# A change to a kernel

A Trainium2 kernel in Tile. Each change is traced through the code before it is run; then its result is given, and at the end why.

## The reference

~~~python
import jax, jax.numpy as jnp
from jax import lax
import numpy as np
D_MODEL = 1024
BATCH = 1
SEQ = 2048
DEPTH = 1
GRID_W = 64
NA_HEADS = 8
NA_HEAD_DIM = 64
D_ATTN = NA_HEADS * NA_HEAD_DIM
NA_KH = 8
NA_KW = 16
Q_BLOCK_W = 16
K_BLOCK_W = 2 * NA_KW
N_COL_BLOCKS = GRID_W // Q_BLOCK_W
CONV_CH = 512
CONV_K = 31
D_FF = 2816
FFN_CONV_K = 3
D_IN = 3 * D_ATTN + 2 * CONV_CH + 2 * D_MODEL
EPS = 1e-6
NEG = -1e30
kernel_name = "hybrid_natten_conformer_convffn_block"
def _rmsnorm(x, g):
    xf = x.astype(jnp.float32)
    y = xf * lax.rsqrt(jnp.mean(xf * xf, axis=-1, keepdims=True) + EPS)
    return (y * g.astype(jnp.float32)).astype(x.dtype)
def _layernorm(x, g, b):
    xf = x.astype(jnp.float32)
    mu = jnp.mean(xf, axis=-1, keepdims=True)
    var = jnp.mean(jnp.square(xf - mu), axis=-1, keepdims=True)
    y = (xf - mu) * lax.rsqrt(var + EPS)
    return (y * g.astype(jnp.float32) + b.astype(jnp.float32)).astype(x.dtype)
def _dwconv_centred(x, w, b):
    k = w.shape[0]
    pad = k // 2
    y = lax.conv_general_dilated(
        x, w[:, None, :].astype(x.dtype), window_strides=(1,), padding=[(pad, pad)],
        dimension_numbers=("NWC", "WIO", "NWC"), feature_group_count=x.shape[-1])
    return y + b.astype(x.dtype)
def _neighbourhood_attention(q, k, v, rpb):
    bsz, s, h, dh = q.shape
    rows = s // GRID_W
    kh = min(NA_KH, rows)
    scale = NA_HEAD_DIM ** -0.5
    qg = q.reshape(bsz, rows, GRID_W, h, dh)
    kg = k.reshape(bsz, rows, GRID_W, h, dh)
    vg = v.reshape(bsz, rows, GRID_W, h, dh)
    col = jnp.arange(GRID_W)
    col_start = jnp.clip(col - NA_KW // 2, 0, GRID_W - NA_KW)
    blk_start = jnp.minimum(col_start[jnp.arange(N_COL_BLOCKS) * Q_BLOCK_W],
                            GRID_W - K_BLOCK_W)
    key_col = blk_start[:, None] + jnp.arange(K_BLOCK_W)
    q_col = col.reshape(N_COL_BLOCKS, Q_BLOCK_W)
    cs = col_start.reshape(N_COL_BLOCKS, Q_BLOCK_W)
    kc = key_col[:, None, :]
    in_win = (kc >= cs[..., None]) & (kc < cs[..., None] + NA_KW)
    col_off = jnp.clip(kc - q_col[..., None] + NA_KW - 1, 0, 2 * NA_KW - 2)
    rpb_col = rpb.astype(jnp.float32)[:, :, col_off]
    mask = in_win[None, None, :, :, None, :]
    def one_row(r):
        rs = jnp.clip(r - kh // 2, 0, rows - kh)
        q_r = lax.dynamic_index_in_dim(qg, r, axis=1, keepdims=False)
        q_r = q_r.reshape(bsz, N_COL_BLOCKS, Q_BLOCK_W, h, dh)
        k_r = lax.dynamic_slice_in_dim(kg, rs, kh, axis=1)[:, :, key_col]
        v_r = lax.dynamic_slice_in_dim(vg, rs, kh, axis=1)[:, :, key_col]
        row_off = rs + jnp.arange(kh) - r + NA_KH - 1
        bias = jnp.take(rpb_col, row_off, axis=1).transpose(0, 2, 3, 1, 4)
        sc = jnp.einsum("bnqhd,bknjhd->bhnqkj", q_r, k_r).astype(jnp.float32) * scale
        sc = jnp.where(mask, sc + bias[None], NEG)
        p = jax.nn.softmax(sc.reshape(bsz, h, N_COL_BLOCKS, Q_BLOCK_W, kh * K_BLOCK_W), axis=-1)
        p = p.reshape(sc.shape).astype(v.dtype)
        o = jnp.einsum("bhnqkj,bknjhd->bnqhd", p, v_r)
        return o.reshape(bsz, GRID_W, h * dh)
    out = lax.map(one_row, jnp.arange(rows))
    return out.transpose(1, 0, 2, 3).reshape(bsz, s, h * dh)
def setup_inputs(seed: int = 0) -> dict:
    key = jax.random.key(seed)
    ks = jax.random.split(key, 20)
    n = jax.random.normal
    f32 = jnp.float32
    L = DEPTH
    return {
        "x": n(ks[0], (BATCH, SEQ, D_MODEL), f32),
        "norm1_g": 1.0 + 0.05 * n(ks[1], (L, D_MODEL), f32),
        "w_in": n(ks[2], (L, D_MODEL, D_IN), f32) * D_MODEL ** -0.5,
        "b_in": 0.01 * n(ks[3], (L, D_IN), f32),
        "rpb": 0.1 * n(ks[4], (L, NA_HEADS, 2 * NA_KH - 1, 2 * NA_KW - 1), f32),
        "w_na_out": n(ks[5], (L, D_ATTN, D_MODEL), f32) * D_ATTN ** -0.5,
        "conv_dw_w": n(ks[6], (L, CONV_K, CONV_CH), f32) * CONV_K ** -0.5,
        "conv_dw_b": 0.01 * n(ks[7], (L, CONV_CH), f32),
        "conv_ln_g": 1.0 + 0.05 * n(ks[8], (L, CONV_CH), f32),
        "conv_ln_b": 0.01 * n(ks[9], (L, CONV_CH), f32),
        "w_conv_out": n(ks[10], (L, CONV_CH, D_MODEL), f32) * CONV_CH ** -0.5,
        "w_out": n(ks[11], (L, D_MODEL, D_MODEL), f32) * D_MODEL ** -0.5,
        "norm2_g": 1.0 + 0.05 * n(ks[12], (L, D_MODEL), f32),
        "w_up": n(ks[13], (L, D_MODEL, 2 * D_FF), f32) * D_MODEL ** -0.5,
        "ffn_dw_w": n(ks[14], (L, FFN_CONV_K, 2 * D_FF), f32) * FFN_CONV_K ** -0.5,
        "ffn_dw_b": 0.01 * n(ks[15], (L, 2 * D_FF), f32),
        "w_down": n(ks[16], (L, D_FF, D_MODEL), f32) * D_FF ** -0.5,
        "norm_f_g": 1.0 + 0.05 * n(ks[17], (D_MODEL,), f32),
    }
def reference(x, norm1_g, w_in, b_in, rpb, w_na_out, conv_dw_w, conv_dw_b, conv_ln_g,
              conv_ln_b, w_conv_out, w_out, norm2_g, w_up, ffn_dw_w, ffn_dw_b, w_down,
              norm_f_g):
    bsz, s, _ = x.shape
    splits = np.cumsum([D_ATTN, D_ATTN, D_ATTN, CONV_CH, CONV_CH, D_MODEL]).tolist()
    for l in range(DEPTH):
        h = _rmsnorm(x, norm1_g[l])
        z = h @ w_in[l] + b_in[l]
        q, k, v, c_a, c_b, g_a, g_b = jnp.split(z, splits, axis=-1)
        qh = q.reshape(bsz, s, NA_HEADS, NA_HEAD_DIM)
        kh = k.reshape(bsz, s, NA_HEADS, NA_HEAD_DIM)
        vh = v.reshape(bsz, s, NA_HEADS, NA_HEAD_DIM)
        br_a = _neighbourhood_attention(qh, kh, vh, rpb[l]) @ w_na_out[l]
        u = c_a * jax.nn.sigmoid(c_b)
        u = _dwconv_centred(u, conv_dw_w[l], conv_dw_b[l])
        u = jax.nn.silu(_layernorm(u, conv_ln_g[l], conv_ln_b[l]))
        br_b = u @ w_conv_out[l]
        merged = jax.nn.sigmoid(g_a) * br_a + jax.nn.sigmoid(g_b) * br_b
        x = x + merged @ w_out[l]
        h2 = _rmsnorm(x, norm2_g[l])
        up = _dwconv_centred(h2 @ w_up[l], ffn_dw_w[l], ffn_dw_b[l])
        gate, val = jnp.split(up, 2, axis=-1)
        x = x + (jax.nn.gelu(gate, approximate=False) * val) @ w_down[l]
    return _rmsnorm(x, norm_f_g)
_drawn_inputs = setup_inputs
def setup_inputs(seed=0):
    import zlib
    import numpy as np
    out = dict(_drawn_inputs(seed))
    spreads = {}
    factors = {'b_in': 8.0,
     'rpb': 7.15,
     'conv_dw_b': 8.0,
     'conv_ln_g': 2.821,
     'conv_ln_b': 8.0,
     'ffn_dw_b': 7.514}
    for name, (base, spread) in spreads.items():
        noise = np.random.default_rng([zlib.crc32(name.encode()), seed]).standard_normal(out[name].shape)
        drawn = base * np.exp(spread * noise) if base else spread * noise
        out[name] = __import__('jax').numpy.asarray(drawn.astype(out[name].dtype))
    for name, factor in factors.items():
        out[name] = (out[name] * factor).astype(out[name].dtype)
    return out
~~~

## The kernel

This version passes the check below. Parts that the changes do not touch are left out, as marked.

~~~python
import itertools
from contextlib import ExitStack
import numpy as np
import concourse.bacc as _bacc
import concourse.bass as bass
import concourse.tile as tile
from concourse import mybir
from concourse.bass_utils import run_bass_kernel_spmd as _run
from concourse.masks import make_identity
F32 = mybir.dt.float32
F32R = mybir.dt.float32r
BF16 = mybir.dt.bfloat16
# ... lines 13 to 15 left out
PSUM = bass.MemoryType.PSUM
DRAM = bass.MemoryType.DRAM
S = 2048
D = 1024
KC = D // 128
HALF = 1024
# ... lines 22 to 24 left out
FF = 2816
NF = FF // 128
EPS = 1e-6
NEG = -1e30
BIG = 3.0e38
COL_START = (0, 8, 24, 32)
# ... lines 31 to 33 left out
BANKS = (
# ... lines 35 to 37 left out
    ((6, ((2, 3), (3, 1))), (7, ((3, 2),))),
)
C_BIN, C_G1, C_G2, C_DWB, C_LNG, C_LNB, C_FFB = 0, 36, 44, 52, 56, 60, 64
# ... lines 41 to 53 stand in the diff
        for q in range(16):
            cs = min(max(16 * n + q - 8, 0), 48)
# ... lines 56 to 59 left out
class Block:
    def __init__(self, tc, ctx, a):
        self.tc, self.nc, self.ctx, self.a = tc, tc.nc, ctx, a
    def T(self, shape, dtype=F32, name="t"):
        tag = self.tags.get(name, "e")
        return self.tp.tile(shape, dtype, name=name, tag=tag, bufs=self.bufs[tag])
    def split(self, hi, lo, src):
        self.nc.scalar.activation(hi, src, AF.Copy)
        self.nc.vector.tensor_tensor(lo, src, hi.bitcast(F32), op=ALU.subtract)
    def split_weights(self, raw):
        wh = self.wp.tile([128, 8, 128], F32R, name="wh", tag="wh")
        wl = self.wp.tile([128, 8, 128], F32R, name="wl", tag="wl")
        self.split(wh, wl, raw)
        return wh, wl
    def raw(self, *shape):
        return self.wp.tile(list(shape) or [128, 8, 128], F32, name="wraw", tag="wraw", bufs=NRAW)
    def col(self, base, i):
        return self.cols[:, base + i : base + i + 1]
    def rsqrt(self, y, v, t):
        nc = self.nc
        nc.vector.tensor_scalar(y.bitcast(I32), v.bitcast(I32), 1, None, ALU.arith_shift_right)
        nc.vector.tensor_scalar(y.bitcast(I32), y.bitcast(I32), -1.0, float(0x5F3759DF), ALU.mult, ALU.add)
        nc.vector.tensor_scalar(v, v, -0.5, None, ALU.mult)
        for _ in range(3):
            if y.shape[-1] == 1:
                nc.vector.scalar_tensor_tensor(t, y, y, v, ALU.mult, ALU.mult)
            else:
                nc.vector.tensor_tensor(t, y, y, op=ALU.mult)
                nc.vector.tensor_tensor(t, t, v, op=ALU.mult)
            nc.vector.scalar_tensor_tensor(y, t, 1.5, y, ALU.add, ALU.mult)
    def rstd(self, ms, n):
        v, r, t = [self.sp.tile([128, 1], F32, name=x, tag=x) for x in ("v", "r", "rt")]
# ... lines 92 to 99 stand in the diff
    def constants(self):
        nc, a = self.nc, self.a
        cp = self.cp
        self.ident = cp.tile([128, 128], F32, name="ident")
# ... lines 104 to 108 left out
        self.ones = cp.tile([128, 128], F32R, name="ones")
        one = self.T([128, 128], name="one")
# ... lines 111 to 117 left out
            ps = self.pp.tile([128, 512], F32, name="pt", tag="pt")
# ... lines 119 to 138 left out
    def bias_tables(self):
        nc, a = self.nc, self.a
        self.bd = self.dp.tile([HEADS, 3, 128, 1280], F32, name="bd")
        pad = self.dp.tile([8, 15, 64], F32, name="rpad")
# ... lines 143 to 148 stand in the diff
        nc.sync.dma_start(pad.rearrange("h r c -> (h r) c"), z)
        for q in range(16):
# ... lines 151 to 163 stand in the diff
            )
            nc.vector.tensor_copy(e[:, 7:15], f[:, 3:11])
# ... lines 166 to 175 left out
        for n in (2, 1, 0):
            for qr in range(8):
# ... lines 178 to 184 left out
                    put(n, qr, 896, 12, ev, 7 - qr)
                else:
# ... lines 187 to 197 stand in the diff
            g = self.col(gcol, kc)
            nc.scalar.activation(hi, ps[:, :n], AF.Copy, scale=g)
            nc.vector.scalar_tensor_tensor(lo, ps[:, :n], g, hi.bitcast(F32), ALU.mult, ALU.subtract)
            yield
    def x_tiles(self, t0, n, tile):
        xs = [tile() for _ in range(n)]
        for i, x in enumerate(xs):
# ... lines 205 to 211 stand in the diff
        yield from self.transposed(xs, C_G1, lambda kc: [X[kc][:, o + c : o + c + w] for o in (0, 512)])
    def matmuls(self, w, X):
        wh, wl = w
        ps = self.pp.tile([128, 512], F32, name="mm", tag="mm")
        mm = self.nc.tensor.matmul
        for kc in range(KC):
# ... lines 218 to 224 left out
    def w_in(self, chunk):
        raw = self.raw()
        w = self.a["w_in"][0].rearrange("(k p) c -> p k c", p=128)
        self.nc.sync.dma_start(raw, w[:, :, chunk * 128 : chunk * 128 + 128])
        return self.split_weights(raw)
    def piece(self, chunk, w, X, t0):
# ... lines 231 to 237 stand in the diff
            for b in range(2):
                yield from self.piece(i, w, X[b], half * HALF + b * 512)
    def pair(self, i, j, X, half):
# ... lines 241 to 260 left out
        hi = self.T([128, 4, 128], F32R, name="qh")
        lo = self.T([128, 4, 128], F32R, name="ql")
# ... lines 263 to 270 left out
        hi = self.T([128, 512], F32R, name="kh")
        lo = self.T([128, 512], F32R, name="kl")
        nc.scalar.activation(hi, ps, AF.Identity, bias=b)
# ... lines 274 to 277 left out
    def end_v(self, chunk, ps, t0):
        nc = self.nc
        v = self.T([128, 512], name="vT")
        nc.scalar.activation(v, ps, AF.Identity, bias=self.col(C_BIN, chunk))
        def rest():
            pt = self.pp.tile([128, 512], F32, name="pt", tag="s")
# ... lines 284 to 286 left out
            for j in range(2):
# ... lines 288 to 291 left out
                t = t0 + j * 256
                c = (chunk - 8) * 256
                nc.sync.dma_start(
# ... lines 295 to 300 stand in the diff
        t = self.T([128, 512], name="sig")
        nc.scalar.activation(t, ps, AF.Tanh, scale=0.5, bias=self.bhalf[:, chunk : chunk + 1])
        nc.vector.tensor_scalar(t, t, 0.5, 0.5, ALU.mult, ALU.add)
# ... lines 304 to 313 left out
        nc.scalar.activation(t, ps, AF.Tanh, scale=0.5, bias=self.bhalf[:, chunk : chunk + 1])
        i = chunk - 20
        nc.sync.dma_start(self.gs[i // 8, (i % 8) * 128 : (i % 8) * 128 + 128, t0 : t0 + 512], t)
    def conv(self, t0, n):
        nc = self.nc
        lo, hi = max(t0 - 15, 0), min(t0 + n + 15, S)
        off = lo - (t0 - 15)
        for i in range(4):
# ... lines 322 to 328 left out
            acc = self.cvp.tile([128, n], F32, name="acc", tag="acc")
# ... lines 330 to 336 left out
            yield
    def channel_mean(self, hi, lo):
        ps = self.pp.tile([128, 512], F32, name="pt", tag="pt")
# ... lines 340 to 414 stand in the diff
        if n == 0:
            if h % 2 == 0:
                state["att"] = P.tile([128, S], F32, name="att", tag="att", bufs=1)
# ... lines 418 to 430 left out
        return dict(state, h=h, n=n, probs=[])
    def att_scores(self, u):
        nc, P = self.nc, self.atp
        kv = u["ks"].rearrange("p (r c) -> p r c", c=64)
        q, bias, st = u["q"], u["bias"], COL_START[u["n"]]
        for rt in range(4):
# ... lines 437 to 446 left out
                )
            b0, bw = BIAS_COLS[rt]
# ... lines 449 to 499 stand in the diff
        nc.vector.tensor_tensor(
            att[mine].rearrange("p (r c) -> p r c", c=64)[:, :, n * 16 : n * 16 + 16],
            ot[mine].rearrange("p (r c) -> p r c", c=16),
# ... lines 503 to 509 stand in the diff
                hi = self.T([128, 512], F32R, name="ah")
                lo = self.T([128, 512], F32R, name="al")
                self.split(hi, lo, att[:, qd * 512 : qd * 512 + 512])
                for s, x in ((0, hi), (1, lo)):
                    nc.sync.dma_start(self.at[ch, qd, s, :], x.bitcast(F32))
    def flush(self):
# ... lines 516 to 534 stand in the diff
            return [[pool.tile([128, w], F32R, name="act", tag="act") for _ in range(KC)] for _ in range(2)]
        def drain(*gens):
            for g in gens:
                for _ in g:
# ... lines 539 to 545 stand in the diff
                X0 = acts(xp, 1024)
                first = self.pair(16, 12, X0, 0)
                h0 = self.hT(X0[0], 0, xs[0])
# ... lines 549 to 552 left out
                self.mix(itertools.islice(first, 95), (chain(h0, self.hT(X0[1], 0, xs[1])), 6 * MM_US))
                for _ in first:
                    pass
# ... lines 556 to 597 stand in the diff
                    t = self.ap.tile([128, 1028], F32R, name="act", tag="act")
                    nc.sync.dma_start(
# ... lines 600 to 622 stand in the diff
                nc.scalar.activation(m[:, 0:512], t[:, 0], AF.Copy, scale=0.5)
                nc.vector.scalar_tensor_tensor(
# ... lines 625 to 694 stand in the diff
            for kc in kcs:
                for x, y in ((0, 0), (0, 1), (1, 0)):
                    for b in range(3):
                        mm(
                            ps[:, b, 0:344],
                            w[x][:, kc],
                            H[kc][y][:, 342 * b : 342 * b + 344],
# ... lines 702 to 724 stand in the diff
                    c = self.fp.tile([128, 3, 342], F32, name=f"c{e}", tag=f"c{e}", bufs=2 - e)
                    tap = lambda k: self.fw[:, k * 2 * NF + ch : k * 2 * NF + ch + 1]
                    nc.scalar.activation(c, ps[:, :, 1:343], AF.Identity, scale=tap(1), bias=self.col(C_FFB, ch))
# ... lines 728 to 738 left out
        def down_group(j, G):
# ... lines 740 to 747 left out
            for tt in range(8):
                tok = slice(tt * 128, tt * 128 + 128)
                for nh in range(2):
                    c = slice(nh * 512, nh * 512 + 512)
                    ps = self.fps.tile([128, 512], F32, name="dn", tag="dn")
                    for e in range(2):
# ... lines 754 to 756 left out
                        mm(ps, gl[:, tok], wh[:, c], start=False, stop=e == 1)
                    nc.vector.tensor_tensor(acc[tt][:, c], ps, acc[tt][:, c], op=ALU.add)
# ... lines 759 to 770 stand in the diff
        if k.get("space") != DRAM:
            k["reuse_waits"] = "tile"
        return self.tc.tile_pool(name=name, bufs=bufs, **k)
    def run(self):
        tc, nc, ctx = self.tc, self.nc, self.ctx
# ... lines 776 to 784 left out
        self.ys = dt("ys", [CC, S])
        self.cs = dt("cs", [CC, 4, 2, 512])
        self.at = dt("at", [512, 4, 2, 512])
# ... lines 788 to 798 stand in the diff
        with ExitStack() as c:
            self.pp = _Psum(pool(c, "psb", 1, space=PSUM), {"mm": 2, "s": 2, "pt": 2})
# ... lines 801 to 803 left out
        with ExitStack() as c:
            self.fp = pool(c, "f", 1)
            self.fps = pool(c, "fps", 2, space=PSUM)
            self.gf = self.fp.tile([128, D], F32, name="gf")
# ... lines 808 to 822 stand in the diff
]
def kernel(**inputs):
# ... lines 825 to 837 left out
~~~

## The check

Each version is built for the chip and then run in the instruction-level simulator with its race detector on. The run must end, and the outputs must be finite and agree with the reference within bounds. A version can fail by a data race, a semaphore race, a deadlock, NaN or inf, wrong values, a read of memory that it has not written, or a refusal by the build. The simulator fills memory that was never written with NaN and refuses most reads of bytes that still belong to an earlier tile. Tile gives a tile its slot at its first write; tiles of one tag take their slots in the order in which the code first writes them, while other ready work may be reordered; a deadlock over slots is found when the kernel is built. The race detector takes semaphore waits and drains, with what follows from them, as order. Queue order serves between TensorE's matmuls and transposes, except in the row-tile case below; on another engine it does not order a compute instruction's write after an earlier compute instruction's read, whatever the distance. It also counts as data races, when nothing orders them, two engines on one PSUM bank and 32-partition quadrant, reads included; two matmuls from different row tiles of one tiling mode into one bank and quadrant; and two Pool instructions in which different Q7 cores both read or both write the same 16 partitions, the cores being counted from each operand's start partition. A wait on an engine's compute instruction covers its earlier compute instructions. Most reads of SBUF or PSUM bytes last written under another tensor's name are refused, padding included.

## Change 1, to the kernel above

~~~diff
--- before.py
+++ after.py
@@ -41,13 +41,13 @@
 NACT = 16
 NRAW = 3
 MM_US = 0.216
-CV_A, ATT_P, LN_A = 3.4, 0.54, 2
+CV_A, CV_T, ATT_P, LN_A, LN_P = 3.4, 8.0, 0.52, 8, 5.0
+E_A, AV_LAG, LN_B = 10, 2, 6.0
 _LN = ("y", "sq", "lt", "ch", "cl", "yh", "yl", "sh", "sl")
-TAGS_A = {n: "x" for n in (*_LN, "x", "re", "rt", "colsrc", "one")}
-BUFS_A = {"x": 5, "e": 6}
-TAGS_B = {"gt": "gt", "x": "x", "y": "y", "sq": "y", "lt": "y", "lv": "lv", "lr": "lr"}
-TAGS_B |= {n: "st" for n in ("h2", "ch", "cl", "yh", "yl", "sh", "sl")}
-BUFS_B = {"gt": 2, "x": 3, "y": 2, "lv": 1, "lr": 1, "st": 3}
+TAGS_A = {}
+BUFS_A = {"e": E_A}
+TAGS_B = {"gt": "gt", "x": "x", "lv": "lv", "lr": "lr", "h2": "h2"} | {n: "l" for n in _LN}
+BUFS_B = {"gt": 2, "x": 4, "l": 7, "lv": 1, "lr": 1, "h2": 4}
 def column_mask():
     m = np.full((HEADS, 16, 3, 32), NEG, np.float32)
     for n in (0, 1, 3):
@@ -92,8 +92,7 @@
         self.nc.vector.tensor_scalar(v, ms, 1.0 / n, EPS, ALU.mult, ALU.add)
         self.rsqrt(r, v, t)
         return r
-    def sumsq(self, x):
-        junk = self.sp.tile([128, D], BF16, name="junk", tag="junk", bufs=1)
+    def sumsq(self, x, junk):
         ms = self.sp.tile([128, 1], F32, name="ms", tag="ms")
         self.nc.scalar.activation(junk, x, AF.Square, accum_out=ms)
         return ms
@@ -143,6 +142,15 @@
         rtd = self.dp.tile([3, 16, 120, 32], F32, name="rtd")
         full = self.dp.tile([128, 3, 15, 32], F32, name="rfull")
         ext = self.dp.tile([128, 3, 23, 32], F32, name="rext")
+        pad3 = self.T([128, 48], name="zero")
+        nc.vector.memset(pad3, 0.0)
+        for c, w in ((0, 1), (S + 1, 3)):
+            for s in range(2):
+                nc.sync.dma_start(
+                    self.h2[s, :, :, c : c + w].rearrange("k p t -> p k t"),
+                    pad3[:, s * 24 : s * 24 + 8 * w].rearrange("p (k t) -> p k t", t=w),
+                )
+        yield
         z = self.T([120, 64], name="rz")
         nc.vector.memset(z, 0.0)
         nc.sync.dma_start(z[:, 16:47], a["rpb"].rearrange("o h r c -> (o h r) c"))
@@ -151,13 +159,17 @@
             nc.sync.dma_start(
                 rtd[:, q], bass.AP(pad.tensor, pad.offset + 15 - q, [[8, 3], [64, 120], [1, 32]])
             )
+            if q % 2:
+                yield
         m = self.T([128, 3, 32], name="rm")
         nc.sync.dma_start(m.rearrange("p n c -> p (n c)"), a["mask"])
         for n in range(3):
             f = self.T([128, 15, 32], name="rt")
             for h in range(HEADS):
                 nc.sync.dma_start(f[h * 16 : h * 16 + 16], rtd[n, :, h * 15 : h * 15 + 15, :])
-            e = self.T([128, 23, 32], name="re")
+                if h % 2:
+                    yield
+            e = self.xt.tile([128, 23, 32], F32, name="re", tag="xt")
             nc.vector.memset(e, NEG)
             nc.vector.scalar_tensor_tensor(
                 f, f, 8.0, m[:, n : n + 1, :].broadcast_to([128, 15, 32]), ALU.mult, ALU.add
@@ -187,11 +199,11 @@
                     put(n, qr, 896, 4, ev, 0)
                     put(n, qr, 1024, 8, fv, 7 - qr)
                 yield
-    def transposed(self, xs, gcol, dst):
+    def transposed(self, xs, gcol, dst, tags=("s", "pt")):
         nc = self.nc
         n = len(xs) * 128
         for kc in range(KC):
-            ps = self.pp.tile([128, 512], F32, name="pt", tag=("s", "pt")[kc % 2])
+            ps = self.pp.tile([128, 512], F32, name="pt", tag=tags[kc % 2])
             for i, x in enumerate(xs):
                 nc.tensor.transpose(ps[:, i * 128 : i * 128 + 128], x[:, kc * 128 : kc * 128 + 128], self.ident)
             hi, lo = dst(kc)
@@ -205,7 +217,8 @@
             self.nc.sync.dma_start(x, self.a["x"][0, t0 + i * 128 : t0 + i * 128 + 128, :])
         return xs
     def hT(self, X, c, xs):
-        rs = [self.rstd(self.sumsq(x), D) for x in xs]
+        junk = lambda: self.xt.tile([128, D], BF16, name="junk", tag="junk", bufs=1)
+        rs = [self.rstd(self.sumsq(x, junk()), D) for x in xs]
         for x, r in zip(xs, rs):
             self.nc.vector.tensor_scalar(x, x, r, None, ALU.mult)
         w = len(xs) * 128
@@ -231,7 +244,8 @@
         ps = yield from self.matmuls(w, X)
         kind = ("q", "k", "v", "a", "b")[chunk // 4] if chunk < 20 else "g"
         getattr(self, "end_" + kind)(chunk, ps, t0)
-        self.done.add((chunk, t0))
+        if kind != "v":
+            self.done.add((chunk, t0))
     def chunks(self, ids, X, half):
         for i in ids:
             w = self.w_in(i)
@@ -295,6 +309,7 @@
                     self.vs[t : t + 256, c : c + 256].rearrange("(t p) c -> p t c", p=128),
                     o.rearrange("p t h s c -> p t (h s c)").bitcast(F32),
                 )
+            self.done.add((chunk, t0))
         self.later.append(rest)
     def end_b(self, chunk, ps, t0):
         nc = self.nc
@@ -340,75 +355,82 @@
         for j, t in enumerate((hi, lo)):
             for c in range(4):
                 self.nc.tensor.matmul(
-                    ps[:, :256], self.ones, t[:, c], start=(j == 0 and c == 0), stop=(j == 1 and c == 3)
+                    ps[:, :128], self.ones, t[:, c], start=(j == 0 and c == 0), stop=(j == 1 and c == 3)
                 )
-        return ps
-    def layernorm(self, p):
+        return ps[:, 0:128]
+    def layernorm(self, p, ahead=False):
         nc = self.nc
-        t0 = p * 256
-        y = self.T([128, 4, 256], name="y")
-        nc.sync.dma_start(y, self.ys[:, t0 : t0 + 256].rearrange("(c p) t -> p c t", p=128))
-        yh = self.T([128, 4, 256], F32R, name="yh")
-        yl = self.T([128, 4, 256], F32R, name="yl")
+        T = lambda name, dt=F32: self.T([128, 4, 128], dt, name=name)
+        all4 = lambda x: x.rearrange("p (o t) -> p o t", o=1).broadcast_to([128, 4, 128])
+        def load(p):
+            y = self.Y[p] = T("y")
+            nc.sync.dma_start(y, self.ys[:, p * 128 : p * 128 + 128].rearrange("(c p) t -> p c t", p=128))
+        if p not in self.Y:
+            load(p)
+            yield
+        y = self.Y.pop(p)
+        yh, yl = T("yh", F32R), T("yl", F32R)
         self.split(yh, yl, y)
         yield
         mu = self.channel_mean(yh, yl)
-        nc.vector.tensor_tensor(
-            y, y, mu[:, 0:256].rearrange("p (o t) -> p o t", o=1).broadcast_to([128, 4, 256]), op=ALU.subtract
-        )
+        nc.vector.tensor_tensor(y, y, all4(mu), op=ALU.subtract)
         yield
-        sq = self.T([128, 4, 256], name="sq")
+        sq, sh, sl = T("sq"), T("sh", F32R), T("sl", F32R)
         nc.scalar.activation(sq, y, AF.Square)
-        sh = self.T([128, 4, 256], F32R, name="sh")
-        sl = self.T([128, 4, 256], F32R, name="sl")
         self.split(sh, sl, sq)
+        if ahead:
+            load(p + 1)
         yield
         var = self.channel_mean(sh, sl)
-        v = self.T([128, 2, 256], name="lv")
-        r = self.T([128, 1, 256], name="lr")
-        nc.vector.tensor_scalar(v[:, 0], var[:, 0:256], EPS, None, ALU.add)
-        self.rsqrt(r[:, 0], v[:, 0], v[:, 1])
-        nc.vector.tensor_tensor(
-            y, y, r.broadcast_to([128, 4, 256]), op=ALU.mult
-        )
+        v = self.T([128, 2, 128], name="lv")
+        r = self.T([128, 128], name="lr")
+        nc.vector.tensor_scalar(v[:, 0], var, EPS, None, ALU.add)
+        self.rsqrt(r, v[:, 0], v[:, 1])
+        nc.vector.tensor_tensor(y, y, all4(r), op=ALU.mult)
         for c in range(4):
             nc.vector.tensor_scalar(y[:, c], y[:, c], self.col(C_LNG, c), self.col(C_LNB, c), ALU.mult, ALU.add)
-        t = self.T([128, 4, 256], name="lt")
+        t = T("lt")
         nc.scalar.activation(t, y, AF.Tanh, scale=0.5)
         yield
         nc.vector.scalar_tensor_tensor(t, t, 1.0, y, ALU.add, ALU.mult)
-        hi = self.T([128, 4, 256], F32R, name="ch")
-        lo = self.T([128, 4, 256], F32R, name="cl")
+        hi, lo = T("ch", F32R), T("cl", F32R)
         nc.scalar.activation(hi, t, AF.Copy, scale=0.5)
         nc.vector.scalar_tensor_tensor(lo, t, 0.5, hi.bitcast(F32), ALU.mult, ALU.subtract)
-        qd, off = p // 2, (p % 2) * 256
+        qd, off = p // 4, p % 4 * 128
         for s, x in ((0, hi), (1, lo)):
             nc.sync.dma_start(
-                self.cs[:, qd, s, off : off + 256].rearrange("(c p) t -> p c t", p=128), x.bitcast(F32)
+                self.cs[:, qd, s, off : off + 128].rearrange("(c p) t -> p c t", p=128), x.bitcast(F32)
             )
+        self.normed = p + 1
         yield
     def attention(self):
         units = [(h, n) for h in range(HEADS) for n in range(4)]
-        state = {}
-        cur, scores = None, iter(())
+        state, todo = {}, []
+        cur = None
         for u in [*units, None]:
-            nxt = None
+            nxt, scores = None, iter(())
             if u:
                 need = {(c + u[0] // 2, t0) for c in (0, 4, 8) for t0 in range(0, S, 512)}
                 while not need <= self.done:
                     yield
-                self.flush()
                 nxt = self.att_loads(*u, state)
                 scores = self.att_scores(nxt)
                 yield
-            for k, _ in enumerate(self.att_values(cur) if cur else ()):
+            for bank in range(4 if cur else 0):
+                todo.append((cur, bank, *self.att_transpose(cur, bank)))
                 yield
-                if k in (1, 3, 5, 6):
-                    next(scores, None)
+                if len(todo) > AV_LAG:
+                    self.att_values(*todo.pop(0))
                     yield
+                for _ in scores:
+                    yield
+                    break
             for _ in scores:
                 yield
             cur = nxt
+        for t in todo:
+            self.att_values(*t)
+            yield
     def att_loads(self, h, n, state):
         nc, P = self.nc, self.atp
         rows = slice(h * 64, h * 64 + 64)
@@ -449,51 +471,48 @@
             t = P.tile([128, 512], F32, name="ts", tag="ts")
             mx = self.sp.tile([128, 1], F32, name="mx", tag="mx")
             nc.vector.tensor_tensor_reduce(t[:, :w], ps[:, :w], bias[:, b0 : b0 + bw], -0.125, BIG, ALU.add, ALU.min, mx)
-            p = P.tile([128, w], F32, name="p", tag=f"p{rt}", bufs=1)
+            p = P.tile([128, w], F32, name="p", tag=f"p{rt}")
             sm = self.sp.tile([128, 1], F32, name="sm", tag="sm")
             nc.scalar.activation(p, t[:, :w], AF.Exp, bias=mx, scale=-1.0, accum_out=sm)
             rc = self.sp.tile([128, 1], F32, name="rc", tag="rc")
             nc.vector.reciprocal(rc, sm)
-            nc.scalar.activation(p, p, AF.Copy, scale=rc)
+            nc.vector.tensor_scalar(p, p, rc, None, ALU.mult)
             u["probs"].append(p)
             yield
-    def att_values(self, u):
+    def att_transpose(self, u, bank):
+        nc, P = self.nc, self.atp
+        pt = self.pp.tile([128, 512], F32, name="pt", tag="pt")
+        parts = [x for _, ps in BANKS[bank] for x in ps]
+        for i, (rt, ch) in enumerate(parts):
+            nc.tensor.transpose(
+                pt[:, i * 128 : i * 128 + 128], u["probs"][rt][:, ch * 128 : ch * 128 + 128], self.ident
+            )
+        c = len(parts) * 128
+        ph = P.tile([128, 512], F32R, name="ph", tag="ph", bufs=AV_LAG + 1)
+        pl = P.tile([128, 512], F32R, name="pl", tag="pl", bufs=AV_LAG + 1)
+        self.split(ph[:, :c], pl[:, :c], pt[:, :c])
+        return ph, pl
+    def att_values(self, u, bank, ph, pl):
         nc, P = self.nc, self.atp
         h, n, v, att = u["h"], u["n"], u["v"], u["att"]
-        ot = self.pp.tile([128, 512], F32, name="ot", tag="ot")
-        def av(bank, ph, pl):
-            c = 0
-            for g, parts in bank:
-                q0, wq = parts[0][0] * 128, len(parts) * 128
-                for s, x in ((0, ph), (1, pl)):
-                    nc.tensor.matmul(
-                        ot[:, q0 : q0 + wq],
-                        v[:, g],
-                        x[:, c : c + wq],
-                        start=(g == 0 and s == 0),
-                        stop=(g == 7 and s == 1),
-                        skip_group_check=True,
-                    )
-                c += wq
-        todo = None
-        for bank in BANKS:
-            pt = self.pp.tile([128, 512], F32, name="pt", tag="pt")
-            c = 0
-            for g, parts in bank:
-                for rt, ch in parts:
-                    nc.tensor.transpose(
-                        pt[:, c : c + 128], u["probs"][rt][:, ch * 128 : ch * 128 + 128], self.ident
-                    )
-                    c += 128
-            ph = P.tile([128, 512], F32R, name="ph", tag="ph")
-            pl = P.tile([128, 512], F32R, name="pl", tag="pl")
-            self.split(ph[:, :c], pl[:, :c], pt[:, :c])
-            yield
-            if todo:
-                av(*todo)
-                yield
-            todo = (bank, ph, pl)
-        av(*todo)
+        if bank == 0:
+            u["ot"] = self.pp.tile([128, 512], F32, name="ot", tag="ot")
+        ot = u["ot"]
+        c = 0
+        for g, parts in BANKS[bank]:
+            q0, wq = parts[0][0] * 128, len(parts) * 128
+            for s, x in ((0, ph), (1, pl)):
+                nc.tensor.matmul(
+                    ot[:, q0 : q0 + wq],
+                    v[:, g],
+                    x[:, c : c + wq],
+                    start=(g == 0 and s == 0),
+                    stop=(g == 7 and s == 1),
+                    skip_group_check=True,
+                )
+            c += wq
+        if bank < 3:
+            return
         mine, other = (slice(0, 64), slice(64, 128)) if h % 2 == 0 else (slice(64, 128), slice(0, 64))
         tmp = P.tile([128, 512], F32, name="tmp", tag="ts")
         nc.scalar.activation(tmp[mine], ot[other], AF.Copy)
@@ -503,7 +522,6 @@
             tmp[mine].rearrange("p (r c) -> p r c", c=16),
             op=ALU.add,
         )
-        yield
         if h % 2 == 1 and n == 3:
             ch = slice((h // 2) * 128, (h // 2) * 128 + 128)
             for qd in range(4):
@@ -516,19 +534,20 @@
         while self.later:
             self.later.pop(0)()
     def mix(self, main, *sides):
-        due = [0.0] * len(sides)
+        self.sides = [[gen, period, 0.0] for gen, period in sides]
         for _ in main:
             if self.later and self.wait > 0:
                 self.wait -= 1
             elif self.later:
                 self.later.pop(0)()
                 self.wait = 12
-            for n, (gen, period) in enumerate(sides):
-                due[n] += MM_US
-                while due[n] >= period:
-                    due[n] -= period
-                    next(gen, None)
+            for side in self.sides:
+                side[2] += MM_US
+                while side[2] >= side[1]:
+                    side[2] -= side[1]
+                    next(side[0], None)
     def phase_a(self):
+        self.Y = {}
         self.later, self.wait, self.sig, self.done = [], 12, {}, set()
         chain = itertools.chain
         def acts(pool, w):
@@ -539,7 +558,7 @@
                     pass
             self.flush()
         with self.tc.manual_schedule(engines={mybir.EngineType.PE}):
-            with self.pool("x0", 16) as xp:
+            with self.pool("x0", 16) as xp, self.pool("xt", 4) as self.xt:
                 tile = lambda: self.ap.tile([128, 1028], F32, name="act", tag="act")[:, :D]
                 xs = [self.x_tiles(0, 4, tile)]
                 self.constants()
@@ -556,42 +575,44 @@
                 X1 = acts(self.ap, 1028)
                 def half1():
                     for t in range(0, 8, 2):
-                        xs = self.x_tiles(HALF + t * 128, 2, lambda: self.T([128, D], name="x"))
+                        xs = self.x_tiles(HALF + t * 128, 2, lambda: self.xt.tile([128, D], F32, name="x", tag="xt"))
                         yield from self.hT(X1[t // 4], t % 4 * 128, xs)
                 h1, bt = half1(), self.bias_tables()
                 self.mix(self.chunks((17, 13, 18, 14, 19, 15), X0, 0), (h1, 1.6))
                 drain(h1)
-                self.mix(self.chunks((16, 12, 17, 13, 18, 14, 19, 15), X1, 1), (bt, 3.0))
+                self.mix(self.chunks((16, 12, 17, 13, 18, 14, 19, 15), X1, 1), (bt, 6.0))
                 cv = chain(self.conv(0, 1024), self.conv(1024, 1024))
-                self.mix(self.chunks((*range(12), *range(20, 36)), X0, 0), (cv, CV_A), (bt, 3.0))
+                self.mix(self.chunks((*range(12), *range(20, 36)), X0, 0), (cv, CV_A), (bt, 6.0))
                 drain(bt)
             with self.pool("att", 2) as self.atp:
                 att = self.attention()
-                ln = (None for p in range(LN_A) for _ in self.layernorm(p))
+                ln = (None for p in range(LN_A) for _ in self.layernorm(p, p < LN_A - 1))
                 self.mix(self.chunks((0, 4, 8, 20), X1, 1), (cv, CV_A))
                 rest = (21, 22, 1, 5, 9, 23, 24, 25, 26, 2, 6, 10, 27, 28, 29, 3, 7, 11, 30, 31, 32, 33)
-                self.mix(self.chunks(rest, X1, 1), (att, ATT_P), (cv, 4.0), (ln, 12.0))
+                self.mix(self.chunks(rest, X1, 1), (att, ATT_P), (cv, CV_T), (ln, LN_P))
                 drain(att)
                 self.mix(self.pair(34, 35, X1, 1))
                 drain(cv, ln)
     def phase_b(self):
         nc, a = self.nc, self.a
         mm = nc.tensor.matmul
-        woh, wol = [], []
-        def load_wo():
-            w = a["w_out"][0].rearrange("(k p) c -> p k c", p=128)
-            for i in range(KC):
+        woh, wol, pre = [], [], {}
+        wna = a["w_na_out"][0].rearrange("(k p) c -> p k c", p=128)
+        wcv = a["w_conv_out"][0].rearrange("(k p) c -> p k c", p=128)
+        wo = a["w_out"][0].rearrange("(k p) c -> p k c", p=128)
+        ln = (None for p in range(LN_A, 16) for _ in self.layernorm(p, p < 15))
+        def load_wo(n):
+            for i in range(len(woh), len(woh) + n):
                 raw = self.raw(128, D)
-                nc.sync.dma_start(raw, w[:, i, :])
+                nc.sync.dma_start(raw, wo[:, i, :])
                 hi = self.wop.tile([128, D], F32R, name="woh", tag=f"woh{i}")
                 lo = self.wop.tile([128, D], F32R, name="wol", tag=f"wol{i}")
                 self.split(hi, lo, raw)
                 woh.append(hi)
                 wol.append(lo)
-        wna = a["w_na_out"][0].rearrange("(k p) c -> p k c", p=128)
-        wcv = a["w_conv_out"][0].rearrange("(k p) c -> p k c", p=128)
-        ln = (None for p in range(LN_A, 8) for _ in self.layernorm(p))
-        for qd in range(4):
+        def load_z(qd):
+            while self.normed < 4 * qd + 4:
+                next(ln)
             Z = []
             for src in (self.at, self.cs):
                 for kc in range(4):
@@ -600,23 +621,44 @@
                         t[:, :1024].bitcast(F32), src[kc * 128 : kc * 128 + 128, qd].rearrange("p s t -> p (s t)")
                     )
                     Z.append(t)
-            M = []
-            for d in range(8):
+            return Z
+        def load_w(i):
+            if i < 32:
+                c = slice(i % 8 * 128, i % 8 * 128 + 128)
                 raw = self.raw()
-                nc.sync.dma_start(raw[:, 0:4], wna[:, :, d * 128 : d * 128 + 128])
-                nc.sync.dma_start(raw[:, 4:8], wcv[:, :, d * 128 : d * 128 + 128])
-                wh, wl = self.split_weights(raw)
-                t = self.T([128, 2, 512], name="gt")
+                nc.sync.dma_start(raw[:, 0:4], wna[:, :, c])
+                nc.sync.dma_start(raw[:, 4:8], wcv[:, :, c])
+                pre["raw", i] = raw
+        def load_gate(i):
+            if i < 32:
+                qd, d = i // 8, i % 8
+                t = pre["gt", i] = self.T([128, 2, 512], name="gt")
                 nc.sync.dma_start(
                     t, self.gs[:, d * 128 : d * 128 + 128, qd * 512 : qd * 512 + 512].rearrange("a p t -> p a t")
                 )
+        def load_x(t):
+            if t < 16:
+                x = self.T([128, D], name="x")
+                nc.sync.dma_start(x, a["x"][0, t * 128 : t * 128 + 128, :])
+                pre["x", t] = x
+        def merged(qd, Z, M):
+            for d in range(8):
+                i = qd * 8 + d
+                load_w(i + 2)
+                if i + 1 < 32:
+                    pre["w", i + 1] = self.split_weights(pre.pop(("raw", i + 1)))
+                wh, wl = pre.pop(("w", i))
                 ps = self.pp.tile([128, 2, 512], F32, name="mm", tag="mm")
                 for br in range(2):
                     for k in range(4):
                         kc = br * 4 + k
                         mm(ps[:, br], wh[:, kc], Z[kc][:, 0:512], start=k == 0, stop=False)
+                        yield
                         mm(ps[:, br], wh[:, kc], Z[kc][:, 512:1024], start=False, stop=False)
+                        yield
                         mm(ps[:, br], wl[:, kc], Z[kc][:, 0:512], start=False, stop=k == 3)
+                        yield
+                t = pre.pop(("gt", i))
                 nc.vector.scalar_tensor_tensor(t, t, 1.0, ps, ALU.add, ALU.mult)
                 nc.vector.tensor_tensor(t[:, 0], t[:, 0], t[:, 1], op=ALU.add)
                 m = self.ap.tile([128, 1028], F32R, name="act", tag="act")
@@ -625,70 +667,99 @@
                     m[:, 512:1024], t[:, 0], 0.5, m[:, 0:512].bitcast(F32), ALU.mult, ALU.subtract
                 )
                 M.append(m)
-                if d < 5:
-                    next(ln, None)
-                    next(ln, None)
-                if qd == 0 and d == 0:
-                    load_wo()
-            for g in range(2):
-                xs = []
-                for i in range(2):
-                    tt = g * 2 + i
+                load_gate(i + 2)
+                if qd == 0:
+                    load_wo(1)
+        def main():
+            Z = load_z(0)
+            for i in range(2):
+                load_w(i)
+                load_gate(i)
+            pre["w", 0] = self.split_weights(pre.pop(("raw", 0)))
+            for qd in range(4):
+                M, xs = [], []
+                yield from merged(qd, Z, M)
+                if qd < 3:
+                    Z = load_z(qd + 1)
+                else:
+                    self.H = [self.h_pair(0, kc) for kc in range(3)]
+                load_x(qd * 4)
+                load_x(qd * 4 + 1)
+                for tt in range(4):
                     t0 = qd * 512 + tt * 128
-                    x = self.T([128, D], name="x")
-                    nc.sync.dma_start(x, a["x"][0, t0 : t0 + 128, :])
                     ps = self.pp.tile([128, 2, 512], F32, name="mm", tag="mm")
                     for kc in range(KC):
                         mh = M[kc][:, tt * 128 : tt * 128 + 128]
                         ml = M[kc][:, 512 + tt * 128 : 640 + tt * 128]
-                        for nh in range(2):
-                            c = slice(nh * 512, nh * 512 + 512)
-                            mm(ps[:, nh], mh, woh[kc][:, c], start=kc == 0, stop=False)
-                            mm(ps[:, nh], mh, wol[kc][:, c], start=False, stop=False)
-                        for nh in range(2):
-                            c = slice(nh * 512, nh * 512 + 512)
-                            mm(ps[:, nh], ml, woh[kc][:, c], start=False, stop=kc == KC - 1)
+                        for l, r in ((mh, woh), (mh, wol), (ml, woh)):
+                            for nh in range(2):
+                                mm(
+                                    ps[:, nh],
+                                    l,
+                                    r[kc][:, nh * 512 : nh * 512 + 512],
+                                    start=kc == 0 and l is mh and r is woh,
+                                    stop=kc == KC - 1 and l is ml,
+                                )
+                                yield
+                    x = pre.pop(("x", qd * 4 + tt))
                     nc.vector.tensor_tensor(x, ps.rearrange("p b t -> p (b t)"), x, op=ALU.add)
                     nc.sync.dma_start(self.x2[t0 : t0 + 128, :], x)
-                    r = self.rstd(self.sumsq(x), D)
-                    nc.vector.tensor_scalar(x, x, r, None, ALU.mult)
-                    xs.append(x)
-                st = []
-                def dst(kc):
-                    if kc % 4 == 0:
-                        st.append([self.T([128, 4, 256], F32R, name="h2") for _ in range(2)])
-                    return [t[:, kc % 4] for t in st[-1]]
-                for _ in self.transposed(xs, C_G2, dst):
-                    pass
-                t0 = qd * 512 + g * 256
-                for k in range(2):
-                    for s in range(2):
-                        nc.sync.dma_start(
-                            self.h2[s, k * 4 : k * 4 + 4, :, 1 + t0 : 257 + t0].rearrange("k p t -> p k t"),
-                            st[k][s].bitcast(F32),
-                        )
+                    r = self.rstd(self.sumsq(x, ps.rearrange("p b t -> p (b t)")), D)
+                    y = x
+                    if qd == 3 and tt >= 2:
+                        y = self.ap.tile([128, 1028], F32, name="act", tag="act")[:, :D]
+                    nc.vector.tensor_scalar(y, x, r, None, ALU.mult)
+                    xs.append(y)
+                    if tt < 2:
+                        load_x(qd * 4 + tt + 2)
+                    if tt == 1:
+                        self.sides.append([self.h2_tiles(xs[0:2], t0 - 128), 1.9, -4.0])
+                if qd < 3:
+                    self.sides.append([self.h2_tiles(xs[2:4], t0 - 128), 2.4, -4.0])
+            self.h2_rest = xs[2:4]
+        self.mix(main(), (ln, LN_B))
+        for side in self.sides:
+            for _ in side[0]:
+                pass
+    def h2_tiles(self, xs, t0, n=2, tile=None):
+        st = []
+        def dst(kc):
+            if kc % n == 0:
+                st[:] = [tile(s) if tile else self.T([128, n, 256], F32R, name="h2") for s in "hl"]
+            return [t[:, kc % n] for t in st]
+        for kc, _ in enumerate(self.transposed(xs, C_G2, dst, ("s", "s"))):
+            if kc % n == n - 1:
+                for s in range(2):
+                    self.nc.sync.dma_start(
+                        self.h2[s, kc - n + 1 : kc + 1, :, 1 + t0 : 257 + t0].rearrange("k p t -> p k t"),
+                        st[s].bitcast(F32),
+                    )
+            yield
+    def h_pair(self, half, kc):
+        pair = []
+        for s in range(2):
+            t = self.ap.tile([128, 1028], F32R, name="act", tag="act")
+            c = half * HALF
+            self.h_load = self.nc.sync.dma_start(t.bitcast(F32), self.h2[s, kc, :, c : c + 1028])
+            pair.append(t)
+        return pair
     def phase_f(self, half):
         nc, a = self.nc, self.a
         mm = nc.tensor.matmul
         t0 = half * HALF
-        H = []
-        for kc in range(KC):
-            pair = []
-            for s in range(2):
-                t = self.ap.tile([128, 1028], F32R, name="act", tag="act")
-                if half == 0:
-                    nc.sync.dma_start(t[:, 1:1028].bitcast(F32), self.h2[s, kc, :, 1:1028])
-                    nc.vector.tensor_copy(t[:, 0:1], self.zero[:, 0:1])
-                else:
-                    nc.sync.dma_start(t[:, 0:1025].bitcast(F32), self.h2[s, kc, :, 1024:2049])
-                    nc.vector.tensor_copy(t[:, 1025:1028], self.zero)
-                pair.append(t)
-            H.append(pair)
+        H = self.H
+        self.H = []
+        def load_H(n):
+            while len(H) < n:
+                H.append(self.h_pair(half, len(H)))
+            return self.h_load
+        h_last = [load_H(8 if half else 6)]
         acc = []
-        for tt in range(8):
-            x = self.fp.tile([128, D], F32, name="acc", tag="acc", bufs=8)
-            nc.sync.dma_start(x, self.x2[t0 + tt * 128 : t0 + tt * 128 + 128, :])
-            acc.append(x)
+        def load_acc():
+            for tt in range(8):
+                x = self.fp.tile([128, D], F32, name="acc", tag="acc", bufs=8)
+                nc.sync.dma_start(x, self.x2[t0 + tt * 128 : t0 + tt * 128 + 128, :])
+                acc.append(x)
         up = a["w_up"][0].rearrange("(k p) c -> p k c", p=128)
         dn = a["w_down"][0].rearrange("(k p) c -> p k c", p=128)
         def up_mms(ps, w, kcs):
@@ -702,23 +773,39 @@
                             start=kc == 0 and x == 0 and y == 0,
                             stop=kc == KC - 1 and x == 1,
                         )
+        raws = []
+        def up_raw(n):
+            for i in range(len(raws), min(n, 2 * NF)):
+                raw = self.raw()
+                ch = i % 2 * NF + i // 2
+                nc.sync.dma_start(raw, up[:, :, ch * 128 : ch * 128 + 128])
+                raws.append(raw)
         def up_group(j):
             G = []
             for f in (2 * j, 2 * j + 1):
                 pw = []
                 for e in range(2):
                     ch = e * NF + f
-                    raw = self.raw()
-                    nc.sync.dma_start(raw, up[:, :, ch * 128 : ch * 128 + 128])
-                    w = self.split_weights(raw)
+                    up_raw(2 * f + e + 2)
+                    w = self.split_weights(raws[2 * f + e])
                     ps = self.fps.tile([128, 3, 512], F32, name="up", tag="up")
                     pw.append((ps, w))
                     if f or half:
                         up_mms(ps, w, range(KC))
                 if not (f or half):
-                    for k in (0, 4):
-                        for ps, w in pw:
-                            up_mms(ps, w, range(k, k + 4))
+                    for ps, w in pw:
+                        up_mms(ps, w, range(0, 3))
+                    self.pp = _Psum(self.fps, {"s": 2, "pt": 2}, "dn")
+                    tile = lambda s: self.fp.tile([128, HALF], F32R, name="g" + s, tag="g" + s, bufs=4).rearrange(
+                        "p (k t) -> p k t", k=4
+                    )
+                    for _ in self.h2_tiles(self.h2_rest, S - 256, 4, tile):
+                        pass
+                    h_last.append(load_H(8))
+                    for ps, w in pw:
+                        up_mms(ps, w, range(3, 6))
+                    for ps, w in pw:
+                        up_mms(ps, w, range(6, 8))
                 conv = []
                 for e in range(2):
                     ch, ps = e * NF + f, pw[e][0]
@@ -759,12 +846,16 @@
         last = None
         for j in range(NF // 2):
             G = up_group(j)
+            if j == 0:
+                with self.tc.issue_after(h_last[-1].ins):
+                    load_acc()
             if last:
                 down_group(j - 1, last)
             last = G
         down_group(NF // 2 - 1, last)
         for tt in range(8):
-            r = self.rstd(self.sumsq(acc[tt]), D)
+            junk = self.fp.tile([128, D], BF16, name="junk", tag="junk")
+            r = self.rstd(self.sumsq(acc[tt], junk), D)
             nc.vector.scalar_tensor_tensor(acc[tt], acc[tt], r, self.gf, ALU.mult, ALU.mult)
             nc.sync.dma_start(a["out"][0, t0 + tt * 128 : t0 + tt * 128 + 128, :], acc[tt])
     def pool(self, name, bufs, **k):
@@ -788,11 +879,11 @@
         self.x2 = dt("x2", [S, D])
         self.h2 = dt("h2", [2, 8, 128, S + 4])
         self.cp = pool(ctx, "const", 1)
-        self.sp = pool(ctx, "small", 6)
+        self.sp = pool(ctx, "small", 5)
         self.wp = pool(ctx, "w", 2)
         self.ap = pool(ctx, "act", NACT)
         with ExitStack() as c:
-            self.pp = _Psum(pool(c, "psa", 1, space=PSUM), {"mm": 3, "s": 2, "pt": 2, "ot": 1})
+            self.pp = _Psum(pool(c, "psa", 1, space=PSUM), {"mm": 2, "s": 2, "pt": 2, "ot": 2})
             self.tp, self.tags, self.bufs = pool(c, "ta", 1), TAGS_A, BUFS_A
             self.cvp = pool(c, "conv", 1)
             self.phase_a()
@@ -808,15 +899,13 @@
             nc.sync.dma_start(
                 self.gf, self.a["norm_f_g"].rearrange("(o d) -> o d", o=1).broadcast_to([128, D])
             )
-            self.zero = self.fp.tile([128, 3], F32, name="zero")
-            nc.vector.memset(self.zero, 0.0)
             for half in range(2):
                 self.phase_f(half)
 class _Psum:
-    def __init__(self, pool, bufs):
-        self._tile, self._bufs = pool.tile, bufs
+    def __init__(self, pool, bufs, tag=None):
+        self._pool, self._bufs, self._tag = pool, bufs, tag
     def tile(self, shape, dtype, name, tag):
-        return self._tile(shape, dtype, name=name, tag=tag, bufs=self._bufs[tag])
+        return self._pool.tile(shape, dtype, name=self._tag or name, tag=self._tag or tag, bufs=self._bufs[tag])
 _INS = [
     "x", "norm1_g", "w_in", "b_in", "rpb", "w_na_out", "conv_dw_w", "conv_dw_b", "conv_ln_g", "conv_ln_b",
     "w_conv_out", "w_out", "norm2_g", "w_up", "ffn_dw_w", "ffn_dw_b", "w_down", "norm_f_g",
~~~

### Trace

1. Hunks in order.
- Constants: `E_A` = 10, `AV_LAG` = 2, `LN_A` = 8. Tag "e" holds every phase-A tile made through `self.T`, and phase B has tag "l" with 7 slots.
- `sumsq` takes its junk operand from the caller.
- `bias_tables` writes `h2` columns 0 and 2049..2051; `re` moves to pool `xt`.
- `transposed` gains `tags`.
- `done` for v moves into `rest`.
- Layernorm uses 128 tokens and prefetches.
- Attention lags values by two banks. `p{rt}` gets 2 slots, `ph`/`pl` 3, `ot` 2.
- `mix` keeps `self.sides`.
- Phase B is a generator; `h2_tiles` and `h_pair` are new.
- Phase F delays the last H pairs and the accumulator loads. `_Psum` takes a tag.

2. Pad columns. `h2` is [2,8,128,2052]. The loop writes `c, w` = (0,1) and (2049,3) from `pad3[:, s*24 : s*24+8*w]`, at most 48 columns, all memset. `h_pair` reads `c : c + 1028`, so 0..1027 and 1024..2051. Data columns are 1..2048. The pads cover the removed `self.zero` copies, and `bt` is drained in phase A.

3. PSUM banks. Phase A: 2+2+2+2 = 8. Phase B: mm 2×2, s 2, pt 2 = 8. Phase F: up 3×2 and dn 2 = 8, with the new `_Psum(self.fps, ..., "dn")` using the dn slots. `sumsq` now writes Square into `ps`, fp32 over two banks. ScalarE may write 4-byte data to PSUM, and the add that reads `ps` is an earlier tracked access.

4. Attention lag. After the third transpose `todo` has length 3, then one is popped, so 2 remain. The next transpose needs a third `ph`, and there are three. Probabilities: unit u-1 is being transposed while `scores` writes unit u, which makes 2 per `p{rt}`. `ot` of u-2 and u-1 do not overlap in the code, so 2 suffice.
Does `v` need three? At the start for u, u-1 is untransposed and u-2 has banks 2 and 3 pending. If `v` is per unit (lines left out), its load for u waits for av(u-2,3). That matmul is issued before any reader of v(u), and scores(u) do not read v, so PE does not block.

5. `att` has one slot. `state["att"]` for h=2 is created while (1,3) is pending. The printed write of the new tile is in `att_values` at bank 3 of (2,0), emitted after the old tile's `ah`/`al` reads. Each unit keeps its own reference through `dict(state, ...)`. The order holds.

6. Removed `self.flush()`. Now `done` for v is set in `rest`, after the `vs` DMA is emitted. Could `drain(att)` spin for ever on an unflushed v? Chunk 11 precedes 30, 31, 32, 33, that is 4×48 = 192 yields, and each deferred item takes about 12. Both have run before the drain, so that wait ends.

7. Does layernorm read `ys` before conv is emitted? Conv steps before `rest`: 28 chunks ×48×0.216/3.4 ≈ 85, then 4×48×0.216/3.4 ≈ 12, together 97. The first load used to come at 12 µs, near step 100, and now comes at 5 µs, near step 97. The yields in conv are partly left out. The passing version bounds the first 1024-token conv at about 100 steps, so only a count of 98 to 100 would break it. For p≥8, `drain(cv, ln)` comes first. This stays a small risk.

8. Layernorm slots. Step three holds y, yh, yl, sq, sh, sl and the next y: seven. Then `lt` needs one, and yh and yl are free after the first mean. Slots come from a free pool, so the old y still being live does no harm. In phase A, across yields, layernorm holds at most y, sh, sl and y', plus two vT; ten slots suffice. At p=7 `ahead` is False, so nothing crosses the pool change. Phase B begins with p=8 not in `Y` and loads it.

9. `normed` is 8 on entry to B. `load_z(0)` and `load_z(1)` need 4 and 8. `load_z(2)` needs 12 and `load_z(3)` 16; `next(ln)` advances, and `self.normed = 16` is set before the last yield, so StopIteration cannot escape. Main calls `next(ln)` outside ln's own frame. Sides are appended inside main, not while the sides loop iterates.

10. Phase-B slots. act: Z' 8 + M 8 = 16. At qd 3: M 8 + H 6 + two `y` = 16. `x`: four live. The side for xs[0:2] needs about 4 + 15.2 µs and tt 2 and 3 give 20.7 µs, so its transposes are emitted before the next `load_x`. Raws: i+1, i+2 and one for wo make 3. Weights: i and i+1 make 2. gt: two, reloaded after its last read is emitted. All eight wo pairs exist after qd 0.

11. Does `h_pair(0, kc)` read data not yet stored? It needs tokens up to 1026. The first side of qd 2 stores 1024..1279 in about 19 µs, long before merged(3) ends. qd 1's second side ends within merged(2). The stores are emitted first, so Tile orders them.

12. Phase F. `load_H(6)` gives 12 act tiles plus two rest tiles, 14; after the transposes `load_H(8)` gives 16. `h2_tiles(..., 4, tile)` writes [128,4,256] views for kc 0..3 and 4..7, stored to columns 1793..2048. Matmul ranges 0..2, 3..5 and 6..7 keep start at kc 0 and stop at kc 7. `up_raw`: index i gives ch = i%2*22 + i//2, matching e and f, capped at 44. At most one raw is held ahead while down loads take the others. Accumulators are loaded before the first `down_group`. The NoSync edge points backward in the program, and the last H loads wait only for act slots freed by work traced before them, so it makes no cycle.

13. Space in phase B, bytes: act 16×4128 = 66048; wo 65536; w 28672; gt 8192, x 16384, l 14336, lv 1024, lr 512, h2 8192; small 7×5×32 = 1120. Sum 210016. Of the constants, ident and ones are 1024 and the column tables estimate to about 1600, giving about 212640 against about 212,800. The constants are partly left out, so the total cannot be closed. Phase A: act 66048, x0 65536, xt 18432, e 20480, w 28672, small 1120, constants 2624, conv about 8312: about 211224. Both fit on the estimate.

14. Weighing. No race, cycle or unwritten read follows from the printed lines. Remaining risks are the tight space and the earlier first `ys` load. The riskiest new access is `h_pair` reading `h2` during phase B; it is closed by the sides of qd 1 and qd 2 being emitted before it and by the pad writes in `bias_tables`. The forecast is a pass.

Verdict before the run: it passes the check (chance of passing: 79 in 100).

### Result

The version passed the check.

## Why change 1 passed

A near version produced NaN or inf:

~~~text
NonfiniteError: cs_64 has 98304 nan elements, 75%
~~~

From that version to this one:

~~~diff
--- before.py
+++ after.py
@@ -42,7 +42,6 @@
 NRAW = 3
 MM_US = 0.216
-CV_A, CV_T, ATT_P, LN_A, LN_P = 3.4, 8.0, 0.52, 4, 9.0
-POOL_TT = (0, 2, 4, 6)
-E_A, AV_LAG, LN_B = 10, 2, 4.5
+CV_A, CV_T, ATT_P, LN_A, LN_P = 3.4, 8.0, 0.52, 8, 5.0
+E_A, AV_LAG, LN_B = 10, 2, 6.0
 _LN = ("y", "sq", "lt", "ch", "cl", "yh", "yl", "sh", "sl")
 TAGS_A = {}
@@ -403,4 +402,5 @@
                 self.cs[:, qd, s, off : off + 128].rearrange("(c p) t -> p c t", p=128), x.bitcast(F32)
             )
+        self.normed = p + 1
         yield
     def attention(self):
@@ -601,4 +601,5 @@
         wcv = a["w_conv_out"][0].rearrange("(k p) c -> p k c", p=128)
         wo = a["w_out"][0].rearrange("(k p) c -> p k c", p=128)
+        ln = (None for p in range(LN_A, 16) for _ in self.layernorm(p, p < 15))
         def load_wo(n):
             for i in range(len(woh), len(woh) + n):
@@ -611,4 +612,6 @@
                 wol.append(lo)
         def load_z(qd):
+            while self.normed < 4 * qd + 4:
+                next(ln)
             Z = []
             for src in (self.at, self.cs):
@@ -715,5 +718,4 @@
                     self.sides.append([self.h2_tiles(xs[2:4], t0 - 128), 2.4, -4.0])
             self.h2_rest = xs[2:4]
-        ln = (None for p in range(LN_A, 16) for _ in self.layernorm(p, p < 15))
         self.mix(main(), (ln, LN_B))
         for side in self.sides:
@@ -855,9 +857,5 @@
             junk = self.fp.tile([128, D], BF16, name="junk", tag="junk")
             r = self.rstd(self.sumsq(acc[tt], junk), D)
-            if half and tt in POOL_TT:
-                nc.scalar.activation(acc[tt], acc[tt], AF.Copy, scale=r)
-                nc.gpsimd.tensor_tensor(acc[tt], acc[tt], self.gf, op=ALU.mult)
-            else:
-                nc.vector.scalar_tensor_tensor(acc[tt], acc[tt], r, self.gf, ALU.mult, ALU.mult)
+            nc.vector.scalar_tensor_tensor(acc[tt], acc[tt], r, self.gf, ALU.mult, ALU.mult)
             nc.sync.dma_start(a["out"][0, t0 + tt * 128 : t0 + tt * 128 + 128, :], acc[tt])
     def pool(self, name, bufs, **k):
~~~

The easiest place to break is `Z = load_z(qd + 1)`. It reads `cs` for four 128-token blocks, while `ln` runs as a timed side of `mix`. Tile orders a load only behind stores already traced. The line that keeps it right is `while self.normed < 4 * qd + 4:` with `next(ln)`, fed by `self.normed = p + 1`.

The guard is needed here. Before `load_z(2)` main has yielded 192+192+192 = 576 times: 124.4 µs, so 20 steps at `LN_B` 6.0. The store of p=11 comes at step 6+3×5 = 21, and the guard supplies it. Before `load_z(3)`, 960 yields give 34 steps plus that one, against 41 needed; the guard adds six.

The near version had no guard, `LN_A` 4 and `LN_B` 4.5. Before `load_z(1)` it took 192×0.216/4.5 = 9 steps: p=4 stored at step 6, p=5 due at step 11. One block of four was written. The load spans 128×2×512 = 131072 elements; three missing blocks are 128×2×384 = 98304, exactly 75% of it. The message names `cs_64`, not the load; `load_z(1)` is the likely one, as the first that falls short; by the same count `load_z(2)` (27 steps, p=8 stored at 26) and `load_z(3)` (46 steps, p=12 stored at 46) would also lack three blocks. The NaN fill is the message's; the cause comes from the code.

On a chip. No chip run of this version is shown, and a pass in the simulator leaves that open.

The trace in hindsight. Step 9 decided it: it closed `load_z(2)` and `load_z(3)` by the guard, and put `self.normed = 16` before the last yield. It did not count whether the side alone would be late; recounted, it is one step short at `load_z(2)` and seven at `load_z(3)`, six once the guard's step at `load_z(2)` is counted. Steps 7 (conv steps) and 13 (constants, conv) rested on left-out lines or estimates, and step 4 left the slots of `v` to left-out lines. The pass settles those doubts for this build: the space fits, no slot deadlock arises, and the first `ys` load finds written data.

To carry over. When a DRAM producer is emitted by a timed side generator, count its steps against the consumer's point of emission for each trip, or find the guard that forces the missing steps; dependency tracking cannot order a load behind a store not yet traced.
